# Reordering of the sample-attention chunks on PE and DVE, and of the page, cross-attention key and value loads on the SP and Pool queues

A Trainium2 kernel in raw Bass, reviewed for correctness before it was run.

## The reference

~~~python
import math
import jax
import jax.numpy as jnp
from jax import lax
import numpy as np
D_MODEL = 2048
BATCH = 1
SEQ = 256
DEPTH = 2
DEC_BATCH = 8
DEC_SEQ = 1
PAST_LEN = 1024
PAGE_SIZE = 128
CONV_CH = 1024
CONV_WIDTH = 31
CONV_STATE = CONV_WIDTH - 1
MLA_HEADS = 8
QK_NOPE = 128
QK_ROPE = 64
V_DIM = 128
MLA_WIDTH = MLA_HEADS * V_DIM
Q_LORA = 512
KV_LORA = 256
MLA_SCALE = (QK_NOPE + QK_ROPE) ** -0.5
ROPE_BASE = 10000.0
Q_BLOCK = 128
MIX_WIDTH = CONV_CH + MLA_WIDTH
IN_SPLITS = (CONV_CH, CONV_CH, CONV_CH, Q_LORA, KV_LORA, QK_ROPE, MLA_WIDTH)
IN_COLS = 3 * CONV_CH + Q_LORA + KV_LORA + QK_ROPE + MLA_WIDTH
N_MEM = 256
MEM_HEADS = 4
MEM_HEAD_DIM = 128
MEM_WIDTH = MEM_HEADS * MEM_HEAD_DIM
MEM_SCALE = MEM_HEAD_DIM ** -0.5
EPS = 1e-6
kernel_name = "hymba_conformer_mla_memxattn_step"
def rms_norm(x, g):
    xf = x.astype(jnp.float32)
    y = xf * lax.rsqrt(jnp.mean(xf * xf, axis=-1, keepdims=True) + EPS)
    return (y * g.astype(jnp.float32)).astype(x.dtype)
def layer_norm(x, g, b):
    xf = x.astype(jnp.float32)
    mu = jnp.mean(xf, axis=-1, keepdims=True)
    var = jnp.mean(jnp.square(xf - mu), axis=-1, keepdims=True)
    y = (xf - mu) * lax.rsqrt(var + EPS)
    return (y * g.astype(jnp.float32) + b.astype(jnp.float32)).astype(x.dtype)
def rope(x, pos):
    half = QK_ROPE // 2
    inv_freq = ROPE_BASE ** (-jnp.arange(half, dtype=jnp.float32) / half)
    ang = pos.astype(jnp.float32)[:, None] * inv_freq[None, :]
    ang = ang.reshape((ang.shape[0],) + (1,) * (x.ndim - 3) + (half,))
    cos, sin = jnp.cos(ang), jnp.sin(ang)
    xf = x.astype(jnp.float32)
    x1, x2 = xf[..., :half], xf[..., half:]
    return jnp.concatenate([x1 * cos - x2 * sin, x2 * cos + x1 * sin], axis=-1).astype(x.dtype)
def split_in_proj(hn, w_in):
    proj = jnp.einsum("bsd,dc->bsc", hn, w_in)
    idx = np.cumsum(IN_SPLITS)[:-1].tolist()
    return jnp.split(proj, idx, axis=-1)
def causal_depthwise_conv(u_ext, w, b):
    out = lax.conv_general_dilated(
        u_ext, w[:, None, :].astype(u_ext.dtype), window_strides=(1,), padding="VALID",
        dimension_numbers=("NWC", "WIO", "NWC"), feature_group_count=CONV_CH)
    return out + b.astype(out.dtype)
def mla_prompt_attention(q_nope, q_pe, c_kv, k_pe, w_uk, w_uv):
    bsz, s_len = c_kv.shape[:2]
    k_nope = jnp.einsum("bsr,rhe->bshe", c_kv, w_uk)
    v = jnp.einsum("bsr,rhe->bshe", c_kv, w_uv)
    n_blk = s_len // Q_BLOCK
    qn = q_nope.reshape(bsz, n_blk, Q_BLOCK, MLA_HEADS, QK_NOPE).transpose(1, 0, 2, 3, 4)
    qp = q_pe.reshape(bsz, n_blk, Q_BLOCK, MLA_HEADS, QK_ROPE).transpose(1, 0, 2, 3, 4)
    starts = jnp.arange(n_blk, dtype=jnp.int32) * Q_BLOCK
    key_pos = jnp.arange(s_len, dtype=jnp.int32)
    def block(args):
        qn_b, qp_b, start = args
        s = (jnp.einsum("bqhe,bkhe->bhqk", qn_b, k_nope)
             + jnp.einsum("bqhe,bke->bhqk", qp_b, k_pe)).astype(jnp.float32) * MLA_SCALE
        q_pos = start + jnp.arange(Q_BLOCK, dtype=jnp.int32)
        s = jnp.where(key_pos[None, :] <= q_pos[:, None], s, -jnp.inf)
        p = jax.nn.softmax(s, axis=-1).astype(v.dtype)
        return jnp.einsum("bhqk,bkhe->bqhe", p, v)
    out = lax.map(block, (qn, qp, starts))
    return out.transpose(1, 0, 2, 3, 4).reshape(bsz, s_len, MLA_WIDTH)
def mla_sample_attention(q_nope, q_pe, c_new, kpe_new, c_past, kpe_past, w_uk, w_uv):
    bsz, t_len = c_new.shape[:2]
    p_len = c_past.shape[1]
    q_lat = jnp.einsum("bqhe,rhe->bqhr", q_nope, w_uk)
    s_past = (jnp.einsum("bqhr,bkr->bhqk", q_lat, c_past)
              + jnp.einsum("bqhe,bke->bhqk", q_pe, kpe_past)).astype(jnp.float32)
    s_new = (jnp.einsum("bqhr,bkr->bhqk", q_lat, c_new)
             + jnp.einsum("bqhe,bke->bhqk", q_pe, kpe_new)).astype(jnp.float32)
    causal = jnp.tril(jnp.ones((t_len, t_len), dtype=bool))
    s_new = jnp.where(causal, s_new, -jnp.inf)
    s = jnp.concatenate([s_past, s_new], axis=-1) * MLA_SCALE
    p = jax.nn.softmax(s, axis=-1).astype(c_new.dtype)
    o_lat = (jnp.einsum("bhqk,bkr->bqhr", p[..., :p_len], c_past)
             + jnp.einsum("bhqk,bkr->bqhr", p[..., p_len:], c_new))
    o = jnp.einsum("bqhr,rhe->bqhe", o_lat, w_uv)
    return o.reshape(bsz, t_len, MLA_WIDTH)
def mixer_sublayer(x, pos, conv_ctx, lp, past):
    hn = rms_norm(x, lp["norm_mix_pre"])
    a, b_glu, g_conv, q_lat, kv_lat, k_pe, g_mla = split_in_proj(hn, lp["w_in"])
    u = a * jax.nn.sigmoid(b_glu)
    u_ext = jnp.concatenate([conv_ctx.astype(u.dtype), u], axis=1)
    conv_y = causal_depthwise_conv(u_ext, lp["conv_w"], lp["conv_b"])
    conv_out = jax.nn.silu(layer_norm(conv_y, lp["conv_ln_g"], lp["conv_ln_b"])) * jax.nn.silu(g_conv)
    q = jnp.einsum("bsr,rhe->bshe", rms_norm(q_lat, lp["q_norm_g"]), lp["w_uq"])
    q_nope, q_pe = q[..., :QK_NOPE], rope(q[..., QK_NOPE:], pos)
    c_kv = rms_norm(kv_lat, lp["kv_norm_g"])
    k_pe = rope(k_pe, pos)
    if past is None:
        attn = mla_prompt_attention(q_nope, q_pe, c_kv, k_pe, lp["w_uk"], lp["w_uv"])
    else:
        attn = mla_sample_attention(q_nope, q_pe, c_kv, k_pe, past[0], past[1], lp["w_uk"], lp["w_uv"])
    mla_out = attn * jax.nn.silu(g_mla)
    y = jnp.einsum("bsc,cd->bsd", jnp.concatenate([conv_out, mla_out], axis=-1), lp["w_out"])
    x = x + rms_norm(y, lp["norm_mix_post"])
    return x, c_kv, k_pe, u_ext[:, -CONV_STATE:]
def memory_kv(mem, lp):
    mn = rms_norm(mem, lp["norm_mem"])
    mem_k = jnp.einsum("bmd,dhe->bmhe", mn, lp["w_mk"])
    mem_v = jnp.einsum("bmd,dhe->bmhe", mn, lp["w_mv"])
    return mem_k, mem_v
def cross_sublayer(x, mem_k, mem_v, lp):
    hn = rms_norm(x, lp["norm_x_pre"])
    q = jnp.einsum("bsd,dhe->bshe", hn, lp["w_xq"])
    s = jnp.einsum("bshe,bmhe->bhsm", q, mem_k).astype(jnp.float32) * MEM_SCALE
    p = jax.nn.softmax(s, axis=-1).astype(mem_v.dtype)
    o = jnp.einsum("bhsm,bmhe->bshe", p, mem_v)
    y = jnp.einsum("bshe,hed->bsd", o, lp["w_xo"])
    return x + rms_norm(y, lp["norm_x_post"])
def setup_inputs(seed: int = 0) -> dict:
    key = jax.random.key(seed)
    keys = iter(list(jax.random.split(key, 40)))
    n_pages = PAST_LEN // PAGE_SIZE
    n_phys_pages = (DEC_BATCH * n_pages * 5) // 4
    def normal(shape, scale=1.0):
        return scale * jax.random.normal(next(keys), shape, jnp.float32)
    def gain(shape):
        return 1.0 + 0.01 * jax.random.normal(next(keys), shape, jnp.float32)
    page_table = jax.random.permutation(next(keys), n_phys_pages)[: DEC_BATCH * n_pages]
    page_table = page_table.reshape(DEC_BATCH, n_pages).astype(jnp.int32)
    return {
        "x_prompt": normal((BATCH, SEQ, D_MODEL)),
        "x_sample": normal((DEC_BATCH, DEC_SEQ, D_MODEL)),
        "mem_prompt": normal((BATCH, N_MEM, D_MODEL)),
        "cache_kv_latent": normal((n_phys_pages, DEPTH, PAGE_SIZE, KV_LORA)),
        "cache_k_rope": normal((n_phys_pages, DEPTH, PAGE_SIZE, QK_ROPE)),
        "state_conv": normal((DEC_BATCH, DEPTH, CONV_STATE, CONV_CH), 0.5),
        "cache_mem_k": normal((DEC_BATCH, DEPTH, N_MEM, MEM_HEADS, MEM_HEAD_DIM)),
        "cache_mem_v": normal((DEC_BATCH, DEPTH, N_MEM, MEM_HEADS, MEM_HEAD_DIM)),
        "page_table": page_table,
        "norm_mix_pre": gain((DEPTH, D_MODEL)),
        "w_in": normal((DEPTH, D_MODEL, IN_COLS), D_MODEL ** -0.5),
        "conv_w": normal((DEPTH, CONV_WIDTH, CONV_CH), CONV_WIDTH ** -0.5),
        "conv_b": normal((DEPTH, CONV_CH), 0.01),
        "conv_ln_g": gain((DEPTH, CONV_CH)),
        "conv_ln_b": normal((DEPTH, CONV_CH), 0.01),
        "q_norm_g": gain((DEPTH, Q_LORA)),
        "w_uq": normal((DEPTH, Q_LORA, MLA_HEADS, QK_NOPE + QK_ROPE), Q_LORA ** -0.5),
        "kv_norm_g": gain((DEPTH, KV_LORA)),
        "w_uk": normal((DEPTH, KV_LORA, MLA_HEADS, QK_NOPE), KV_LORA ** -0.5),
        "w_uv": normal((DEPTH, KV_LORA, MLA_HEADS, V_DIM), KV_LORA ** -0.5),
        "w_out": normal((DEPTH, MIX_WIDTH, D_MODEL), MIX_WIDTH ** -0.5),
        "norm_mix_post": gain((DEPTH, D_MODEL)),
        "norm_x_pre": gain((DEPTH, D_MODEL)),
        "norm_mem": gain((DEPTH, D_MODEL)),
        "w_xq": normal((DEPTH, D_MODEL, MEM_HEADS, MEM_HEAD_DIM), D_MODEL ** -0.5),
        "w_mk": normal((DEPTH, D_MODEL, MEM_HEADS, MEM_HEAD_DIM), D_MODEL ** -0.5),
        "w_mv": normal((DEPTH, D_MODEL, MEM_HEADS, MEM_HEAD_DIM), D_MODEL ** -0.5),
        "w_xo": normal((DEPTH, MEM_HEADS, MEM_HEAD_DIM, D_MODEL), MEM_WIDTH ** -0.5),
        "norm_x_post": gain((DEPTH, D_MODEL)),
    }
def reference(x_prompt, x_sample, mem_prompt, cache_kv_latent, cache_k_rope, state_conv,
              cache_mem_k, cache_mem_v, page_table,
              norm_mix_pre, w_in, conv_w, conv_b, conv_ln_g, conv_ln_b, q_norm_g, w_uq,
              kv_norm_g, w_uk, w_uv, w_out, norm_mix_post, norm_x_pre, norm_mem,
              w_xq, w_mk, w_mv, w_xo, norm_x_post):
    b_p, s_p = x_prompt.shape[:2]
    b_s, t_s = x_sample.shape[:2]
    n_pages = page_table.shape[1]
    past_len = n_pages * PAGE_SIZE
    pos_p = jnp.arange(s_p, dtype=jnp.int32)
    pos_s = past_len + jnp.arange(t_s, dtype=jnp.int32)
    zero_ctx = jnp.zeros((b_p, CONV_STATE, CONV_CH), x_prompt.dtype)
    xp, xs = x_prompt, x_sample
    lat_p, kpe_p, conv_p, mk_p, mv_p = [], [], [], [], []
    lat_s, kpe_s, conv_s = [], [], []
    for l in range(DEPTH):
        lp = {
            "norm_mix_pre": norm_mix_pre[l], "w_in": w_in[l], "conv_w": conv_w[l],
            "conv_b": conv_b[l], "conv_ln_g": conv_ln_g[l], "conv_ln_b": conv_ln_b[l],
            "q_norm_g": q_norm_g[l], "w_uq": w_uq[l], "kv_norm_g": kv_norm_g[l],
            "w_uk": w_uk[l], "w_uv": w_uv[l], "w_out": w_out[l],
            "norm_mix_post": norm_mix_post[l], "norm_x_pre": norm_x_pre[l],
            "norm_mem": norm_mem[l], "w_xq": w_xq[l], "w_mk": w_mk[l], "w_mv": w_mv[l],
            "w_xo": w_xo[l], "norm_x_post": norm_x_post[l],
        }
        xp, c_kv, k_pe, conv_state = mixer_sublayer(xp, pos_p, zero_ctx, lp, None)
        mem_k, mem_v = memory_kv(mem_prompt, lp)
        xp = cross_sublayer(xp, mem_k, mem_v, lp)
        lat_p.append(c_kv)
        kpe_p.append(k_pe)
        conv_p.append(conv_state)
        mk_p.append(mem_k)
        mv_p.append(mem_v)
        c_past = cache_kv_latent[page_table, l].reshape(b_s, past_len, KV_LORA)
        kpe_past = cache_k_rope[page_table, l].reshape(b_s, past_len, QK_ROPE)
        xs, c_kv, k_pe, conv_state = mixer_sublayer(xs, pos_s, state_conv[:, l], lp, (c_past, kpe_past))
        xs = cross_sublayer(xs, cache_mem_k[:, l], cache_mem_v[:, l], lp)
        lat_s.append(c_kv)
        kpe_s.append(k_pe)
        conv_s.append(conv_state)
    y_prompt = xp
    y_sample = xs
    new_kv_latent_prompt = jnp.stack(lat_p, axis=1)
    new_k_rope_prompt = jnp.stack(kpe_p, axis=1)
    new_conv_prompt = jnp.stack(conv_p, axis=1)
    new_mem_k_prompt = jnp.stack(mk_p, axis=1)
    new_mem_v_prompt = jnp.stack(mv_p, axis=1)
    new_kv_latent_sample = jnp.stack(lat_s, axis=1)
    new_k_rope_sample = jnp.stack(kpe_s, axis=1)
    new_conv_sample = jnp.stack(conv_s, axis=1)
    return (y_prompt, y_sample, new_kv_latent_prompt, new_k_rope_prompt, new_conv_prompt,
            new_mem_k_prompt, new_mem_v_prompt, new_kv_latent_sample, new_k_rope_sample,
            new_conv_sample)
_drawn_inputs = setup_inputs
def setup_inputs(seed=0):
    import zlib
    import numpy as np
    out = dict(_drawn_inputs(seed))
    spreads = {}
    factors = {'norm_mix_pre': 3.941,
     'conv_b': 3.281,
     'conv_ln_g': 5.68,
     'conv_ln_b': 6.259,
     'q_norm_g': 8.0,
     'kv_norm_g': 5.828,
     'norm_mix_post': 6.006,
     'norm_x_pre': 7.425,
     'norm_mem': 4.857,
     'norm_x_post': 6.895}
    for name, (base, spread) in spreads.items():
        noise = np.random.default_rng([zlib.crc32(name.encode()), seed]).standard_normal(out[name].shape)
        drawn = base * np.exp(spread * noise) if base else spread * noise
        out[name] = jnp.asarray(drawn.astype(out[name].dtype))
    for name, factor in factors.items():
        out[name] = (out[name] * factor).astype(out[name].dtype)
    return out
~~~

## The kernel before

This version passed the check below.

Parts that the change does not touch are left out, as marked.

~~~python
import numpy as np
import concourse.bass as bass
from concourse import mybir
F32 = mybir.dt.float32
F32R = mybir.dt.float32r
I32 = mybir.dt.int32
ALU = mybir.AluOpType
ACT = mybir.ActivationFunctionType
AX = mybir.AxisListType.X
ds = bass.ds
P = 128
D = 2048
KC = D // P
TP = 256
NB = 8
T = TP + NB
L = 2
PAGE, NPAGE = 128, 8
NPHYS = 80
CONV_CH, CW = 1024, 31
CS = CW - 1
CC = CONV_CH // P
H, DN, DR, DV = 8, 128, 64, 128
QL, KVL = 512, 256
SCALE = float((DN + DR) ** -0.5)
NM, MH, MD = 256, 4, 128
MSCALE = float(MD ** -0.5)
EPS = 1e-6
NEG = -1.0e30
COL_A, COL_B, COL_G = 0, CONV_CH, 2 * CONV_CH
COL_Q = 3 * CONV_CH
COL_KV = COL_Q + QL
COL_KPE = COL_KV + KVL
COL_GM = COL_KPE + DR
G_MIX, G_POST, G_XPRE, G_MEM, G_XPOST, C_B, LN_G, LN_B, G_Q, G_KV = 0, 16, 32, 48, 64, 80, 88, 96, 104, 108
NPAR = 110
NU = 72
NG = 84
U_KPE, U_HEAD, U_MK, U_OUT, U_MV, U_XQ, U_XO = 6, 8, 40, 44, 60, 64, 68
NST = 2
CHAIN_LAYER = 341
class Count:
    def __init__(self, nc, name, n, first=0):
        self.sem, self.n, self.first = nc.alloc_semaphore(name), n, first
    def at(self, l, k):
        return l * self.n + (k + self.first)
class Chain:
    def __init__(self, nc, eng, name, n):
        self.eng, self.sem, self.n, self.k, self.l = eng, nc.alloc_semaphore(name), n, 0, 0
# ... lines 50 to 55 left out
NP = NB // 2
PR = 32 + NB
QUADS, NCH = NB // 4, 8
PP = 2
KEYS = PP * PAGE
def build(nc, A, O):
    def sb(name, shape, dt=F32):
        return nc.alloc_sbuf_tensor(name, shape, dt)
# ... lines 64 to 97 left out
    OL = sb("OL", [P, 2, H, NB])
    SGD = sb("SGD", [P, H, NB])
    UT = sb("UT", [P, CC, CS + NB])
# ... lines 101 to 103 left out
    ABYTES = KC * T * 4
    BASE = (nc.sbuf_base + 31) // 32 * 32
# ... lines 106 to 110 left out
    M = W + 42016
    HALF = ABYTES // 2
# ... lines 113 to 148 left out
    pTS = at("pTS", [P, 384], W + 35424)
    wukT = [at(f"wukT{g}", [P, 256], o) for g, o in enumerate((W + 36960, W + 24256, B1 + 15 * T * 4, B0 + 15 * T * 4))]
    qlS = at("qlS", [96 + NB, KVL], W + 36960)
    qn8 = at("qn8", [P, 4, NB], W + 28544)
    kpO = at("kpO", [P, 2, DR], W + 29184)
    wuv = at("wuv", [P, 2, 2, DV], W + 38496)
    CPO = ((W, W + 4096), (W + 10240, W + 14336), (M, M + 8704))
    KRO = (W + 8192, W + 18432, M + 4096)
    cp = [[at(f"cp{e}_{pp}", [P, 4, KVL], CPO[e][pp]) for pp in range(PP)] for e in range(3)]
    kr = [at(f"kr{e}", [P, PP, 4, DR], KRO[e]) for e in range(3)]
    KT = at("KT", [P, 2, 4, KEYS], W + 30336)
# ... lines 160 to 171 left out
    HFX = [at(f"HFX{e}", [P, CC, T], (B0, B1)[e]) for e in range(2)]
# ... lines 173 to 179 left out
    R = 96 + NB
    KTO = (W + 21120, W + 25216, M + 4096, M + 8192, A0, A0 + 4096, A0 + 8192, A0 + 12288)
    Kt = [at(f"Kt{b}", [P, 2, MH * MD], KTO[b]) for b in range(NB)]
    KTB = [at(f"KTB{e}", [P, 2, 16, 32], o) for e, o in enumerate((A0 + 16384, A0 + 20480, W + 37632, W + 33536, B1 + 8192, B1 + 12288))]
    sX = [at(f"sX{e}", [P, 2, NM], A0 + 24576 + 2048 * e) for e in range(2)]
    pX = [at(f"pX{e}", [P, 2, TP], A0 + 28672 + 2048 * e) for e in range(2)]
    VTO = KTO[0:4] + (B0 + MH * T * 4, B0 + MH * T * 4 + 4096, M, B0 + MH * T * 4 + 8192)
# ... lines 187 to 195 left out
    def bank(name):
        return nc.alloc_psum_tensor(name, [P, 512], F32)
    U = [bank("U0"), bank("U1")]
    ST = bank("ST")
    HAB = nc.alloc_psum_tensor("HAB", [P, 1024], F32)
    HA, HB = HAB[:, 0:512], HAB[:, 512:1024]
    HC, HD, HE = (bank(n) for n in ("HC", "HD", "HE"))
    allbanks = [U[0], U[1], ST, HA, HB, HC, HD, HE]
    def S(name):
        return nc.alloc_semaphore(name)
# ... lines 206 to 211 left out
    stage_full = [S(f"stage_full{s}") for s in range(NST)]
    split_hi = C("split_hi", NU, NST)
    split_lo = C("split_lo", NU, NST)
    unit_done = C("unit_done", NU, 2)
# ... lines 216 to 261 left out
    km_load = [S(f"km_load{e}") for e in range(4)]
    vm_load = S("vm_load")
    m_zero = C("m_zero", 2)
    xs_mm, xm_rdy, xex, xp_rdy, xT_mm, xT_ev, xv_mm, xv_ev = (
        C(n, MH) for n in ("xs_mm", "xm_rdy", "xex", "xp_rdy", "xT_mm", "xT_ev", "xv_mm", "xv_ev"))
    kb_rdy, ys_mm = C("kb_rdy", NB), C("ys_mm", NB)
    qm_rdy, yex, yo_ev = (C(n, 1) for n in ("qm_rdy", "yex", "yo_ev"))
    ym_dve, ym_pe = C("ym_dve", 3), C("ym_pe", 3)
    YM_BIAS, YM_PROBS, YM_RECIP = 1, 2, 3
    YM_QUERY, YM_KEYS, YM_SUM = 1, 2, 3
# ... lines 272 to 305 left out
    state_s = A["state_conv"].rearrange("b l s c -> s (b l) c")
    def load_pages(eng, l, n, hf):
        q, g, e = n // 4, n % 4, n % 3
        slots = [(j, pp) for j in (2 * hf, 2 * hf + 1) for pp in range(PP)]
# ... lines 310 to 343 left out
    block = nc.Block()
    ctx = block.__enter__()
    @block.sync
    def _(sp):
        sp.dma_start(ident[:, :], A["c_ident"]).then_inc(ident_load, 16)
        x_d = A["x_prompt"].rearrange("a (t p) d -> p (a t) d", p=P)
        def load_x(q):
            w = slice(512 * q, 512 * q + 512)
            sp.dma_start(xN[:, :, w], x_d[:, :, w]).then_inc(x_load[q], 16)
        def load_first(j):
            sp.dma_start(stage[:, j, :].rearrange("p (k n) -> p k n", n=P), w_in[:, 0:KC, COL_KV + P * j:COL_KV + P * (j + 1)]
                         ).then_inc(stage_full[j], 16)
        load_x(0)
        sp.dma_start(xsN[:, :], A["x_sample"].rearrange("b s d -> (b s) d")).then_inc(mem_load, 16)
        load_x(1)
        load_first(0)
        load_x(2)
        load_x(3)
        load_first(1)
        for c in credited:
            sp.sem_inc(c.sem, c.first)
        def load(l, u, s, dst, src):
            sp.wait_ge(split_hi.sem, split_hi.at(l, u - NST + 1))
            sp.wait_ge(split_lo.sem, split_lo.at(l, u - NST + 1))
            sp.dma_start(dst, src).then_inc(stage_full[s], 16)
        def block_of(s, n=P):
            return stage[:, s, 0:KC * n].rearrange("p (k n) -> p k n", n=n)
        for l in range(L):
            for j in range(6):
                col = COL_KV + P * j if j < 2 else COL_Q + P * (j - 2)
                if l or j >= NST:
                    load(l, j, j % NST, block_of(j % NST), w_in[:, ds(l * KC, KC), col:col + P])
            for j in range(2):
                dst = stage[:, j, 0:8 * DR].rearrange("p (k n) -> p k n", n=DR)
                load(l, U_KPE + j, j, dst, w_in[:, ds(l * KC + 8 * j, 8), COL_KPE:COL_KPE + DR])
            for j, (col, h) in enumerate(head_units):
                load(l, U_HEAD + j, j % NST, block_of(j % NST), w_in[:, ds(l * KC, KC), col + h * P:col + (h + 1) * P])
            def load_mk(j):
                load(l, U_MK + j, j % NST, block_of(j % NST), w_mk[:, ds(l * KC, KC), P * j:P * (j + 1)])
            def load_out(j):
                load(l, U_OUT + j, j % NST, block_of(j % NST), w_out[:, ds(l * KC, KC), j * P:(j + 1) * P])
            load_mk(0)
            load_mk(1)
            if l == 0:
                sp.wait_ge(const_load, 16 * 12)
            load_pages(sp, l, 0, 0)
            load_pages(sp, l, 1, 0)
            load_mk(2)
            load_pages(sp, l, 2, 0)
            load_pages(sp, l, 3, 0)
            load_mk(3)
            load_pages(sp, l, 4, 0)
            load_pages(sp, l, 5, 0)
            load_pages(sp, l, 6, 0)
            load_out(0)
            load_pages(sp, l, 7, 0)
            load_out(1)
            load_out(2)
            load_out(3)
            sp.dma_start(O["convs"][:, l, 0:CS - 1, :], A["state_conv"][:, l, 1:CS, :]).then_inc(st_shift, 16)
            with sp.Fori(0, 3) as i:
                for j in range(4):
                    load(l, U_OUT + 4 + j + i * 4, j % NST, block_of(j % NST),
                         w_out[:, ds(l * KC, KC), ds(i * 512 + (512 + j * P), P)])
            for j in range(4):
                load(l, U_MV + j, j % NST, block_of(j % NST), w_mv[:, ds(l * KC, KC), P * j:P * (j + 1)])
            for j in range(4):
                load(l, U_XQ + j, j % NST, block_of(j % NST), w_xq[:, ds(l * KC, KC), P * j:P * (j + 1)])
            for j in range(4):
                if j == 1:
                    sp.wait_ge(vm_load, l * (16 * NB) + 16 * NB)
                load(l, U_XO + j, j % NST, stage[:, j % NST, :].rearrange("p (k n) -> p k n", n=512),
                     w_xo[:, ds(l * MH, MH), 512 * j:512 * (j + 1)])
        y_d = O["yp"].rearrange("a (t p) d -> p (a t) d", p=P)
        for i in range(8):
            q, t = i // 2, i % 2
            sp.wait_ge(fin_dve, 9 + i + (2 if i >= 2 else 0))
            sp.dma_start(y_d[:, t, 512 * q:512 * q + 512], yR[t][:, 512 * q:512 * q + 512]).then_inc(st_y, 16)
        sp.wait_ge(fin_act, 4)
        sp.dma_start(O["ys"].rearrange("b s d -> (b s) d"), ysN[:, :]).then_inc(st_y, 16)
        sp.wait_ge(st_y, 16 * 9)
        sp.wait_ge(st_shift, 16 * L)
    @block.gpsimd
    def _(pool):
        pool.wait_ge(setup_done, 1)
        for b in range(NB):
            q, j = b // 4, b % 4
            pool.dma_start(dmask[32 * j:32 * j + NB, q * NB:(q + 1) * NB],
                           A["c_dmask"][32 * (j % 2):32 * (j % 2) + NB, (b // 2) * NB:(b // 2 + 1) * NB]
                           ).then_inc(const_load, 16)
        pool.dma_start(ptab[:, :], A["page_table"].rearrange("(a b) g -> a (b g)", a=1)).then_inc(const_load, 16)
        for l in range(L):
            wait_apart(pool, unit_done.sem, unit_done.at(l, 2))
            for b in range(NB):
                t = b // 4
                pool.dma_start(ctxN[30 * (b % 4):30 * (b % 4) + 30, t, :],
                               state_s[:, ds(l + L * b, 1), :].rearrange("s a c -> s (a c)")).then_inc(ctx_load, 16)
            def load_up(i, done):
                wait_apart(pool, kv_mm.sem, kv_mm.at(l, done))
                for e in range(2):
                    col = i * 2 * (DN + DR) + e * (DN + DR)
                    pool.dma_start(wuqN[:, :, e, :], w_uq[:, ds(l * 4, 4), ds(col, DN)]).then_inc(wu_load, 16)
# ... lines 446 to 449 left out
                pool.dma_start(wuv[:, :, :, :].rearrange("p k a b -> p k (a b)"),
                               w_uv[:, ds(l * 2, 2), ds(i * 2 * DV, 2 * DV)]).then_inc(wu_load, 16)
            wait_apart(pool, unit_done.sem, unit_done.at(l, 4 if l else 5))
            if l == 0:
                for e in range(L):
                    pool.dma_start(cwN[e][:, :], A["conv_w"][e]).then_inc(taps_load, 16)
                for t, n in ((cosT, "c_cos"), (sinT, "c_sin"), (cmask, "c_mask")):
                    pool.dma_start(t[:, :], A[n]).then_inc(const_load, 16)
                pool.wait_ge(const_load, 16 * 12)
            load_up(0, 0)
            wait_apart(pool, kvt_ev.sem, kvt_ev.at(l, 1))
            pool.dma_start(latp_d[:, ds(l * 2, 2), :], kvO[:, :, :]).then_inc(st_lat, 16)
            for i in range(3):
                if i < 2:
                    wait_apart(pool, unit_done.sem, unit_done.at(l, U_HEAD + 2 + 2 * i))
                    pool.dma_start(memN[i][:, :], A["mem_prompt"].rearrange("a (t p) d -> p (a t) d", p=P)[:, i, :]
                                   ).then_inc(mem_row, 16)
                load_up(i + 1, i * 2 + 2)
            load_pages(pool, l, 0, 1)
            load_pages(pool, l, 1, 1)
            wait_apart(pool, ut_ev.sem, ut_ev.at(l, 2))
            pool.dma_start(convp_d[:, ds(l, 1), :].rearrange("s a c -> s (a c)"), uT[0:CS, :]).then_inc(st_conv, 16)
            pool.dma_start(convs_d[:, ds(l * CS + CS - 1, 1), :].rearrange("b a c -> b (a c)"), uT[CS:CS + NB, :]
                           ).then_inc(st_conv, 16)
            wait_apart(pool, kvt_ev.sem, kvt_ev.at(l, 3))
            pool.dma_start(kpep_d[:, ds(l * 2, 2), :], kpO[:, :, :]).then_inc(st_lat, 16)
            pool.dma_start(lats_d[:, ds(l, 1), :].rearrange("b a r -> b (a r)"), cnew[:, :]).then_inc(st_lat, 16)
            pool.dma_start(kpes_d[:, ds(l, 1), :].rearrange("b a r -> b (a r)"), kpn[:, :]).then_inc(st_lat, 16)
            for n in range(2, NCH):
                load_pages(pool, l, n, 1)
            wait_apart(pool, do_mm.sem, do_mm.at(l, 6))
            for c in range(2):
                pool.dma_start(wuvD[c][:, :], w_uv[:, ds(l * 2 + c, 1), :].rearrange("p a n -> p (a n)")
                               ).then_inc(wuvD_load, 16)
            def store_rows(s):
                wait_apart(pool, mt_ev.sem, mt_ev.at(l, s + 1))
                if s < MH:
                    pool.dma_start(mkp_d[:, ds(l * 2, 2), s * MD:(s + 1) * MD], mkN[:, s % 2, :, :]).then_inc(st_mk[s % 2], 16)
                else:
                    h = s - MH
                    pool.dma_start(mvp_d[:, ds(l * 2, 2), h * MD:(h + 1) * MD], mvN[:, :, h, :]).then_inc(st_mk[s % 2], 16)
            def load_keys(b):
                pool.dma_start(Kt[b][:, :, :], mk_d[:, ds(l * 2 + b * 2 * L, 2), :]).then_inc(km_load[b // 2], 16)
            def load_values(b):
                pool.dma_start(Vt[b][:, :, :], mv_d[:, ds(l * 2 + b * 2 * L, 2), :]).then_inc(vm_load, 16)
            wait_apart(pool, stat.sem, stat.at(l, 6))
            for s in range(2 * MH - 1):
                store_rows(s)
                if s in (0, 2, 4, 5):
                    load_keys((0, 2, 4, 5).index(s))
            store_rows(2 * MH - 1)
            load_values(6)
            pool.wait_ge(x_upd.sem, x_upd.at(l, 4))
            wait_apart(pool, stat.sem, stat.at(l, 7))
            nc.gpsimd.memset(qm[:, :, :, :, :], 0.0).then_inc(m_zero.sem, 1)
            for b in range(4, 6):
                load_keys(b)
            for b in range(2):
                wait_apart(pool, kb_rdy.sem, kb_rdy.at(l, b + 1))
                load_values(b)
            wait_apart(pool, split_hi.sem, split_hi.at(l, U_XQ + 4))
            for b in range(6, NB):
                load_keys(b)
            for b in range(2, 4):
                wait_apart(pool, kb_rdy.sem, kb_rdy.at(l, b + 1))
                load_values(b)
            wait_apart(pool, unit_done.sem, unit_done.at(l, U_XQ + 4))
            nc.gpsimd.memset(pm[:, :, :, :, :], 0.0).then_inc(m_zero.sem, 1)
            for b in (4, 5, 7):
                load_values(b)
        pool.wait_ge(st_lat, 16 * 4 * L)
        pool.wait_ge(st_conv, 16 * 2 * L)
        for e in range(2):
            pool.wait_ge(st_mk[e], 16 * 4 * L)
    @block.tensor
    def _(pe):
        mm, tr = nc.tensor.matmul, nc.tensor.transpose
        pe.wait_ge(ident_load, 16)
        pe.wait_ge(setup_done, 1)
        def x_columns(t, q, bk):
            for c in range(4):
                k = 4 * q + c
                last = tr(bk[:, c * P:(c + 1) * P], xN[:, t, k * P:(k + 1) * P], ident[:, :])
            last.then_inc(pro_mm, 1)
        pe.wait_ge(x_load[0], 16)
        x_columns(0, 0, U[0])
        x_columns(1, 0, U[1])
        pe.wait_ge(mem_load, 16)
        for c in range(KC):
            last = tr(HA[:, c * NB:(c + 1) * NB], xsN[:, c * P:(c + 1) * P], ident[0:NB, 0:NB])
        last.then_inc(pro_mm, 1)
        pe.wait_ge(mix_load, 16)
        tr(HE[:, 0:KC], prow[0:KC, 0, :], ident[0:KC, 0:KC]).then_inc(pro_mm, 1)
        pe.wait_ge(x_load[1], 16)
        x_columns(0, 1, HB)
        x_columns(1, 1, HC)
        pe.wait_ge(x_load[2], 16)
        x_columns(0, 2, HD)
        x_columns(1, 2, ST)
        pe.wait_ge(x_load[3], 16)
        pe.wait_ge(pro_dve, 2)
        x_columns(0, 3, HA)
        pe.wait_ge(pro_dve, 3)
        x_columns(1, 3, HB)
        pe.wait_ge(row_load, 16 * 9)
        pe.wait_ge(pro_act, 2)
        for l in range(L):
            o = KC + l * NPAR
            last = tr(HE[:, o:o + NPAR], prow[:, l, :], ident[0:NPAR, 0:NPAR])
        last.then_inc(pro_mm, 1)
        def row_factors():
            pe.wait_ge(row_diag, 1)
            for t in range(2):
                mm(ST[:, t * P:(t + 1) * P], ones[:, :], diag[:, t * P:(t + 1) * P], start=True, stop=True)
            mm(ST[:, TP:T], ones[0:NB, :], diag[0:NB, TP:T], start=True, stop=True).then_inc(stat.sem, 1)
        def tap_columns():
            pe.wait_ge(taps_load, 16 * L)
            for l in range(L):
                for c in range(CC):
# ... lines 569 to 571 left out
        for l in range(L):
# ... lines 573 to 601 left out
            def sums(n, tiles, prev, waits):
                pe.wait_ge(std.sem, std.at(l, prev))
                for k, x in enumerate(tiles):
                    waits(k)
                    last = mm(ST[:, 0:T], ones[:, :], x, start=(k == 0), stop=(k == len(tiles) - 1))
                last.then_inc(stat.sem, 1)
            def group(tiles, first, last_):
                for j, x in enumerate(tiles):
                    last = mm(ST[32 * j:32 * j + 32, 0:T], ones[:, 0:32], x, start=first, stop=last_)
                return last
# ... lines 612 to 735 left out
            for h in range(H - 1):
# ... lines 737 to 746 left out
                head_values(h)
            def keys(n, k):
                e = n % 3
                if k == 0:
# ... lines 751 to 787 left out
            def probs(n):
# ... lines 789 to 796 left out
                last.then_inc(dpT_mm.sem, 1)
            def values(n):
                e, g = n % 3, n % 4
                pe.wait_ge(dpT_ev.sem, dpT_ev.at(l, n + 1))
# ... lines 801 to 848 left out
            unit(U_MK - 1, 1, Ah, Al)
            latent_turns(1)
            head_turns(H - 1)
            pe.wait_ge(mem_scl, l + 1)
            memory_columns(0)
            wait_apart(pe, ql_ev.sem, ql_ev.at(l, 4))
            for c in range(2):
                tr(HD[0:NB, c * P:(c + 1) * P], kvT[:, c, TP:T], ident[:, :])
            for t in range(2):
                tr(HD[:, 256 + t * DR:256 + (t + 1) * DR], kpeT[0:DR, t * P:(t + 1) * P], ident[0:DR, 0:DR])
            tr(HD[0:NB, 384:384 + DR], kpeT[0:DR, TP:T], ident[0:DR, 0:DR]).then_inc(kvt_mm.sem, 1)
            head_values(H - 1)
            keys(0, 0)
            keys(0, 1)
            memory_columns(1)
            keys(0, 2)
            keys(0, 3)
            keys(0, 4)
            memory_columns(2)
            pe.wait_ge(conv_done.sem, conv_done.at(l, H))
            group([convY[:, c, :] for c in range(4)], True, False)
            group([convY[:, c, :] for c in range(4, CC)], False, True).then_inc(part_mm.sem, 1)
            pe.wait_ge(mf_rdy.sem, mf_rdy.at(l, H))
            pe.wait_ge(kvt_ev.sem, kvt_ev.at(l, 3))
            scores(0)
            memory_columns(3)
            keys(1, 0)
            keys(1, 1)
            memory_columns(4)
            combine(4, 3)
            keys(1, 2)
            memory_columns(5)
            keys(1, 3)
            memory_columns(6)
            keys(1, 4)
            memory_columns(7)
            probs(0)
            scores(1)
            mk(0)
            values(0)
            mk(1)
            def chunk(n, first, second, early=lambda: None, between=lambda: None, late=lambda: None):
                keys(n, 0)
                keys(n, 1)
                for i in first:
                    mk(i)
                early()
                probs(n - 1)
                keys(n, 2)
                keys(n, 3)
                for i in second:
                    mk(i)
                between()
                keys(n, 4)
                late()
                values(n - 1)
                scores(n)
            def both_squares():
                squares_sum(0)
                squares_sum(1)
            def out_part(j, k0, k1, ready=False):
                for k in range(k0, k1):
                    if j == 0 and k < CC:
                        pe.wait_ge(ln_lo.sem, ln_lo.at(l, k + 1))
                    part(U_OUT + j, j, Bhi[:, :, :], Blo[:, :, :], k, k + 1, ready=ready)
            pe.wait_ge(mean_rdy.sem, mean_rdy.at(l, 1))
            chunk(2, (2,), (3, 4), late=both_squares)
            chunk(3, (5,), (6, 7), early=lambda: combine(5, 4))
            chunk(4, (8,), (9,))
            chunk(5, (10,), (11,), early=lambda: outputs(0))
            chunk(6, (12,), (13,))
            chunk(7, (14, 15), (), between=lambda: out_part(0, 0, 3))
            out_part(0, 3, 5)
            out_part(1, 0, 3)
            probs(NCH - 1)
            out_part(1, 3, 5)
            values(NCH - 1)
            out_part(0, 5, CC)
            outputs(1)
            out_part(1, 5, 6)
            kt_wait(pe, l, NCH - 1, 3)
            pe.wait_ge(doT_ev.sem, doT_ev.at(l, 2))
            pe.wait_ge(wuvD_load, l * 32 + 32)
            for i in range(2):
                for c in range(2):
                    for g in range(4):
                        h = 4 * i + g
                        last = mm(HA[32 * g:32 * g + NB, i * DV:(i + 1) * DV], OL[:, c, h, :],
                                  wuvD[c][:, h * DV:(h + 1) * DV], start=(c == 0), stop=(c == 1))
            last.then_inc(o8_mm.sem, 1)
            out_part(1, 6, 7)
            pe.wait_ge(mfd_hi.sem, mfd_hi.at(l, 1))
            for i in range(2):
                last = tr(HA[:, 256 + i * P:256 + i * P + R], oR[0:R, i * DV:(i + 1) * DV], ident[0:R, 0:R])
            last.then_inc(o8_mm.sem, 1)
            out_part(1, 7, CC)
            pe.wait_ge(mlo.sem, mlo.at(l, H))
            pe.wait_ge(mfd_lo.sem, mfd_lo.at(l, 1))
            out_part(0, CC, KC)
            out_part(1, CC, KC)
            pe.wait_ge(mfd_lo.sem, mfd_lo.at(l, 2))
            pe.wait_ge(u_evac.sem, u_evac.at(l, U_OUT + 1))
            out_part(2, 0, 8, ready=True)
            pe.wait_ge(split_lo.sem, split_lo.at(l, U_OUT + 3))
            out_part(2, 8, KC, ready=True)
            out_part(3, 0, KC)
# ... lines 955 to 965 left out
            MB = (Ahi[:, :, 0:NM], Alo[:, :, 0:NM])
# ... lines 967 to 980 left out
            for q in range(4):
                pe.wait_ge(h_lo.sem, h_lo.at(l, 9 + q))
                part(U_XQ, 0, Bhi[:, :, :], Blo[:, :, :], 4 * q, 4 * q + 4)
                if q == 0:
                    mem_rows(7)
# ... lines 986 to 989 left out
            def x_scores(h):
                pe.wait_ge(u_evac.sem, u_evac.at(l, U_XQ + h + 1))
                if h >= 2:
                    pe.wait_ge(xex.sem, xex.at(l, h - 1))
# ... lines 994 to 1014 left out
            XB = (Bhi[:, :, :], Blo[:, :, :])
# ... lines 1016 to 1022 left out
            def y_scores(b):
                pe.wait_ge(kb_rdy.sem, kb_rdy.at(l, b + 1))
                if b == 0:
                    pe.wait_ge(qm_rdy.sem, qm_rdy.at(l, 1))
# ... lines 1027 to 1031 left out
                last.then_inc(ys_mm.sem, 1)
            part(U_XQ + 1, 1, *XB, 0, 4)
            combine(7, 5)
            part(U_XQ + 1, 1, *XB, 4, KC)
            pe.wait_ge(mt_ev.sem, mt_ev.at(l, 7))
            part(U_XQ + 2, 2, *XB, 0, 8, bk=HC)
            x_scores(0)
            part(U_XQ + 2, 2, *XB, 8, KC, bk=HC)
            x_scores(1)
            part(U_XQ + 3, 3, *XB, 0, 8)
            x_transposes(0)
            part(U_XQ + 3, 3, *XB, 8, KC)
            x_values(0)
            y_queries()
# ... lines 1046 to 1070 left out
            pe.wait_ge(ym_dve.sem, ym_dve.at(l, YM_PROBS))
            pe.wait_ge(vm_load, l * (16 * NB) + 16 * NB)
            for b in range(NB):
                for t in range(2):
# ... lines 1075 to 1139 left out
    def _(act):
        A_ = nc.scalar.activation
# ... lines 1142 to 1178 left out
        for l in range(L):
            def hi(u, par2, part=None, half=None, ll=l, first=None):
# ... lines 1181 to 1193 left out
                else:
                    dst = whi[:, s, 0:8 * P].rearrange("p (k a n) -> p k a n", a=2, n=DR)
                    ins = copy(dst[:, :, 0, :], stage[:, s, 0:8 * DR].rearrange("p (k n) -> p k n", n=DR))
                ins.then_inc(split_hi.sem, 1)
            def step(u, n):
                act.wait_ge(unit_done.sem, unit_done.at(l, u + 1))
# ... lines 1200 to 1600 left out
            for h in range(MH):
                step(U_XQ + h, h)
                if h == 0:
                    partial(l, 5)
                if h < 3:
                    hi(U_XQ + h + 2, h)
                if h == 0:
                    root(stat.at(l, 7), l, rsq.at(l, 5), 1.0 / (32 * D))
# ... lines 1609 to 1666 left out
    def _(dve):
        V = nc.vector
# ... lines 1669 to 1682 left out
        for l in range(L):
            ch.l, ch.k = l, 0
            def lo(u, par2, part=None, ll=l):
                s = par2 % 2
                dve.wait_ge(split_hi.sem, split_hi.at(ll, u + 1))
                if part is None:
                    ins = V.tensor_tensor(wlo[:, s, :], stage[:, s, :], whi[:, s, :].bitcast(F32), ALU.subtract)
# ... lines 1690 to 1973 left out
            def d_probs(n):
# ... lines 1975 to 1979 left out
                ins.then_inc(dpT_ev.sem, 1)
            def d_out(n):
                g, e = n % 4, n % 2
                dve.wait_ge(do_mm.sem, do_mm.at(l, n + 1))
# ... lines 1984 to 1986 left out
                else:
# ... lines 1988 to 1993 left out
                    V.scalar_tensor_tensor(oR[:, :], oR[:, :], smD[:, e, 5:6], HE[:, 0:KVL], ALU.mult, ALU.add
                                           ).then_inc(do_ev.sem, 1)
            def d_norm(q):
                ch.wait()
                ch.step(V.reciprocal(smD[:, 1, 4:5], smD[:, 1, 7:8]))
# ... lines 1999 to 2027 left out
                dve.wait_ge(mean_rdy.sem, mean_rdy.at(l, 1))
                V.tensor_tensor(convY[:, :, :], convY[:, :, :], bc(rs[:, :].unsqueeze(1), [P, CC, T]), ALU.add
                                ).then_inc(yc_rdy.sem, 1)
            def scale_half(i):
                dve.wait_ge(ycsq.sem, ycsq.at(l, 2))
                c4 = slice(4 * i, 4 * i + 4)
                V.tensor_tensor(convY[:, c4, :], convY[:, c4, :], bc(rs[:, :].unsqueeze(1), [P, 4, T]), ALU.mult
                                ).then_inc(z_rdy.sem, 1)
            query_rope(H - 1)
            taps(H - 1, 19, CW)
            taps_end(H - 1)
            dve.wait_ge(conv_done.sem, conv_done.at(l, H))
            ch.step(V.tensor_copy(QPt[DR:2 * DR, 1::2, :], QPt[0:DR, 1::2, :]))
            head_max(H - 1)
            head_latent(1)
            V.memset(QPt[0:DR, 1::2, :], 0.0).then_inc(qp_both.sem, 1)
            head_recip(H - 1)
            lo(U_MK, 0)
            conv_gate(H - 1, U_MK - 1)
            latent_columns(1)
            head_gate(H - 1, U_MK)
            mem_lower(0)
            head_lower(H - 1)
            kt_evac(0, 1)
            mem_lower(1)
            kt_evac(0, 3)
            mem_lower(2)
            d_max(0)
            mem_lower(3)
            kt_evac(1, 1)
            mem_lower(4)
            kt_evac(1, 3)
            mem_lower(5)
            mem_lower(6)
            d_probs(0)
            mem_lower(7)
            mean_off()
            d_max(1)
            centre()
            d_out(0)
            lo(U_MK + 1, 1)
            kt_evac(2, 1)
            d_probs(1)
            kt_evac(2, 3)
            d_out(1)
            d_max(2)
            kt_evac(3, 1)
            lo(U_MK + 2, 0)
            d_probs(2)
            kt_evac(3, 3)
            recip(4)
            scale_half(0)
            d_out(2)
            d_max(3)
            kt_evac(4, 1)
            scale_half(1)
            d_probs(3)
            kt_evac(4, 3)
            ln_silu(0)
            lo(U_MK + 3, 1)
            d_out(3)
            d_max(4)
            d_norm(0)
            kt_evac(5, 1)
            d_latent(0)
            ln_silu(1)
            d_probs(4)
            kt_evac(5, 3)
            ln_silu(2)
            ln_silu(3)
            ln_low(0)
            ln_low(1)
            d_out(4)
            d_max(5)
            kt_evac(6, 1)
            ln_silu(4)
            d_probs(5)
            kt_evac(6, 3)
            lo(U_MK + 4, 0)
            d_out(5)
            d_max(6)
            kt_evac(7, 1)
            ln_low(2)
            ln_silu(5)
            d_probs(6)
            kt_evac(7, 3)
            ln_low(3)
            ln_low(4)
            lo(U_MK + 5, 1)
            d_out(6)
            d_max(7)
            ln_silu(6)
            ln_low(5)
            ln_silu(7)
            d_probs(7)
            ln_low(6)
            ln_low(7)
            d_out(7)
            d_norm(1)
            d_latent(1)
            dve.wait_ge(o8_mm.sem, o8_mm.at(l, 2))
            V.tensor_tensor(mfd[:, :, :], HA[:, 256:512].rearrange("p (h x) -> p h x", x=32)[:, :, 0:NB], SGD[:, :, :],
                            ALU.mult).then_inc(mfd_rdy.sem, 1)
            dve.wait_ge(mfd_hi.sem, mfd_hi.at(l, 2))
            V.tensor_tensor(Blo[:, CC:KC, TP:T], mfd[:, :, :], Bhi[:, CC:KC, TP:T].bitcast(F32), ALU.subtract
                            ).then_inc(mfd_lo.sem, 1)
            def add_squares(half, m):
                dve.wait_ge(u_evac.sem, u_evac.at(l, (U_OUT, U_XO)[half] + m + 1))
                if m > 1:
                    dve.wait_ge(ssq_add.sem, ssq_add.at(l, 14 * half + m - 1))
                V.tensor_tensor(ssq[:, :], ssq[:, :] if m > 1 else sqt[:, 0, :], sqt[:, m % 4, :], ALU.add
                                ).then_inc(ssq_add.sem, 1)
            dve.wait_ge(mfd_hi.sem, mfd_hi.at(l, 3))
            V.tensor_tensor(wlo[:, 0, 0:D // 2], stage[:, 0, 0:D // 2], whi[:, 0, 0:D // 2].bitcast(F32), ALU.subtract
                            ).then_inc(mfd_lo.sem, 1)
            dve.wait_ge(split_hi.sem, split_hi.at(l, U_OUT + 3))
            V.tensor_tensor(wlo[:, 0, D // 2:D], stage[:, 0, D // 2:D], whi[:, 0, D // 2:D].bitcast(F32), ALU.subtract
                            ).then_inc(split_lo.sem, 1)
            for m in range(15):
                if m:
                    lo(U_OUT + m + 2, m)
                    add_squares(0, m)
            def residual(n, q):
                c4 = slice(4 * q, 4 * q + 4)
                ch.step(V.tensor_tensor(yg[:, c4, :], yg[:, c4, :], bc(rs[:, :].unsqueeze(1), [P, 4, T]), ALU.mult))
                ch.wait()
                V.tensor_tensor(xT[:, c4, :], xT[:, c4, :], yg[:, c4, :], ALU.add).then_inc(x_upd.sem, 1)
            dve.wait_ge(u_evac.sem, u_evac.at(l, U_MV))
            recip(5)
            lo(U_MV + 1, 1)
            residual(0, 0)
            lo(U_MV + 2, 0)
            residual(0, 1)
            raw_lower(8, 0, Blo, Bhi, G_XPRE)
            lo(U_MV + 3, 1)
            residual(0, 2)
            raw_lower(8, 1, Blo, Bhi, G_XPRE)
            lo(U_MV + 4, 0)
            residual(0, 3)
            raw_lower(8, 2, Blo, Bhi, G_XPRE)
            raw_lower(8, 3, Blo, Bhi, G_XPRE)
            lo(U_MV + 5, 1)
            def x_query(h):
                dve.wait_ge(unit_done.sem, unit_done.at(l, U_XQ + h + 1))
                V.tensor_tensor(qX[:, h, :], (HC if h == 2 else U[h % 2])[:, 0:T], rs[:, :], ALU.mult).then_inc(u_evac.sem, 1)
            def next_lower(q):
# ... lines 2174 to 2196 left out
            def key_blocks(b):
# ... lines 2198 to 2203 left out
                V.transpose(key_slot(b)[:, :, :, :].rearrange("p t c a -> p (t c a)"),
                            Kt[b][:, :, :].rearrange("p t n -> p (t n)")).then_inc(kb_rdy.sem, 1)
            def x_out(h):
                dve.wait_ge(xo_hi.sem, xo_hi.at(l, h + 1 + h // 3))
                V.tensor_tensor(XOlo[:, h, 0:TP], HE[:, 0:TP], XOhi[:, h, 0:TP].bitcast(F32), ALU.subtract
                                ).then_inc(xv_ev.sem, 1)
            lo(U_XQ + 2, 0)
            recip(6)
            x_query(0)
# ... lines 2213 to 2215 left out
            key_blocks(0)
            lo(U_XQ + 3, 1)
            x_max(0)
            key_blocks(1)
            x_norm(0)
            x_query(2)
            x_max(1)
            lo(U_XQ + 4, 0)
            x_norm(1)
            key_blocks(2)
# ... lines 2226 to 2300 left out
_OUTS = [("yp", (1, TP, D)), ("ys", (NB, 1, D)), ("latp", (1, L, TP, KVL)), ("kpep", (1, L, TP, DR)),
# ... lines 2302 to 2323 left out
def kernel(**inputs):
# ... lines 2325 to 2328 left out
    ins = {k: nc.dram_tensor("in_" + k, v.shape, mybir.dt.from_np(v.dtype), kind="ExternalInput").ap()
           for k, v in arrays.items()}
    outs = {k: nc.dram_tensor("out_" + k, shape, F32, kind="ExternalOutput").ap() for k, shape in _OUTS}
# ... lines 2332 to 2335 left out
~~~

## The change

The change shortens the decode-attention pipeline and smooths DMA traffic around it. On PE, `values(n - 1)` and `keys(n, 4)` run before the second group of memory-key matmuls, and DVE takes `d_out(2)` to `d_out(6)` earlier to match. Page chunk 4 is fetched before the last memory-key weight block. Pool fetches cross-attention keys 4 to 7 as soon as their space is free, and paces the value loads with waits on `vm_load` so that only a few are in flight at once.

~~~diff
--- before.py
+++ after.py
@@ -390,10 +390,10 @@
             load_pages(sp, l, 1, 0)
             load_mk(2)
             load_pages(sp, l, 2, 0)
             load_pages(sp, l, 3, 0)
+            load_pages(sp, l, 4, 0)
             load_mk(3)
-            load_pages(sp, l, 4, 0)
             load_pages(sp, l, 5, 0)
             load_pages(sp, l, 6, 0)
             load_out(0)
             load_pages(sp, l, 7, 0)
@@ -496,27 +496,27 @@
             for s in range(2 * MH - 1):
                 store_rows(s)
                 if s in (0, 2, 4, 5):
                     load_keys((0, 2, 4, 5).index(s))
+                if s == 6:
+                    load_keys(4)
+                    load_keys(5)
             store_rows(2 * MH - 1)
-            load_values(6)
+            load_keys(6)
+            load_keys(7)
             pool.wait_ge(x_upd.sem, x_upd.at(l, 4))
             wait_apart(pool, stat.sem, stat.at(l, 7))
             nc.gpsimd.memset(qm[:, :, :, :, :], 0.0).then_inc(m_zero.sem, 1)
-            for b in range(4, 6):
-                load_keys(b)
-            for b in range(2):
+            load_values(6)
+            for b in range(4):
                 wait_apart(pool, kb_rdy.sem, kb_rdy.at(l, b + 1))
-                load_values(b)
-            wait_apart(pool, split_hi.sem, split_hi.at(l, U_XQ + 4))
-            for b in range(6, NB):
-                load_keys(b)
-            for b in range(2, 4):
-                wait_apart(pool, kb_rdy.sem, kb_rdy.at(l, b + 1))
+                if b >= 2:
+                    wait_apart(pool, vm_load, l * (16 * NB) + 16 * (b - 1))
                 load_values(b)
             wait_apart(pool, unit_done.sem, unit_done.at(l, U_XQ + 4))
             nc.gpsimd.memset(pm[:, :, :, :, :], 0.0).then_inc(m_zero.sem, 1)
-            for b in (4, 5, 7):
+            for k, b in enumerate((4, 5, 7)):
+                wait_apart(pool, vm_load, l * (16 * NB) + 16 * (k + 4))
                 load_values(b)
         pool.wait_ge(st_lat, 16 * 4 * L)
         pool.wait_ge(st_conv, 16 * 2 * L)
         for e in range(2):
@@ -895,14 +895,14 @@
                 early()
                 probs(n - 1)
                 keys(n, 2)
                 keys(n, 3)
+                values(n - 1)
+                keys(n, 4)
                 for i in second:
                     mk(i)
                 between()
-                keys(n, 4)
                 late()
-                values(n - 1)
                 scores(n)
             def both_squares():
                 squares_sum(0)
                 squares_sum(1)
@@ -2074,48 +2074,48 @@
             kt_evac(3, 1)
             lo(U_MK + 2, 0)
             d_probs(2)
             kt_evac(3, 3)
+            d_out(2)
             recip(4)
             scale_half(0)
-            d_out(2)
             d_max(3)
             kt_evac(4, 1)
             scale_half(1)
             d_probs(3)
             kt_evac(4, 3)
+            d_out(3)
+            d_norm(0)
             ln_silu(0)
             lo(U_MK + 3, 1)
-            d_out(3)
             d_max(4)
-            d_norm(0)
             kt_evac(5, 1)
             d_latent(0)
             ln_silu(1)
             d_probs(4)
             kt_evac(5, 3)
             ln_silu(2)
+            d_out(4)
             ln_silu(3)
             ln_low(0)
             ln_low(1)
-            d_out(4)
             d_max(5)
             kt_evac(6, 1)
             ln_silu(4)
             d_probs(5)
             kt_evac(6, 3)
+            d_out(5)
             lo(U_MK + 4, 0)
-            d_out(5)
             d_max(6)
             kt_evac(7, 1)
             ln_low(2)
             ln_silu(5)
             d_probs(6)
             kt_evac(7, 3)
             ln_low(3)
+            d_out(6)
             ln_low(4)
             lo(U_MK + 5, 1)
-            d_out(6)
             d_max(7)
             ln_silu(6)
             ln_low(5)
             ln_silu(7)
~~~

## The check

The check is the build for the chip, then a run in the instruction-level simulator with its race detector on. The run must end, and the outputs must be finite and agree with the reference within bounds. The ways it can end:

A. it passes
B. a data race: two accesses to the same memory (SBUF, PSUM or DRAM) that nothing orders, a PSUM bank conflict among them
C. a semaphore race: a wait that different increments can meet, or an increment or clear that is not ordered with a wait and can change what the wait sees
D. deadlock or hang: instructions wait on each other for ever, whether the build finds the cycle, the simulator stops, or the run times out
E. NaN or inf turns up in an output or on the way
F. wrong values: finite, but they differ from the reference by more than the check allows
G. a read of memory that was never written or still holds another tile's data, or an access out of bounds
H. the build refuses the kernel: no space, an operand or instruction that the hardware rules do not allow, or a check of the builder such as low-precision accumulation
I. the chip stops the program with an error

## The review, before the run

**Value-load pacing on `vm_load` (least trusted).** All eight `load_values` of a layer increment the one semaphore `vm_load` by 16. Before the change, the visible waits on it (SP and PE) were for the full `l * (16 * NB) + 16 * NB`, which only all eight loads can meet.

The new waits are partial. With l = 0:
- Pool issues values 6, 0 and 1, and then at b = 2 waits for 16 with up to 48 outstanding.
- At b = 3 it waits for 32 with four loads issued.
- After the `pm` memset it waits for 64, 80 and 96 with five, six and seven loads issued.

Nothing confirms that load 6 finished before loads 0 and 1 were issued. `kb_rdy` orders key blocks, not value loads. Load 0 or load 1 can therefore supply the first 16 as well as load 6 can, or the sixteen engine increments can be a mixture. The Trainium skill, "DMA: Bandwidth & Descriptors", says DMAs have no FIFO completion and that in-flight transfers sharing a semaphore make an intermediate count meaningless.

No data depends on these waits, because the consumers still wait for 128. The values would be right, but the wait itself is ambiguous. Elsewhere the kernel avoids this pattern with `x_load[q]`, `stage_full[s]`, `st_mk[s % 2]` and `km_load[b // 2]`. A detector that treats same-queue DMAs as FIFO would accept it; nothing shown supports that.

**Keys 4 to 7 into the A region.** `KTO[4:8]` covers A0 to A0+16384, which appears to hold `Ahi`, read by the U_MV matmuls through `MB`. Keys 4 and 5 now follow `store_rows(6)`, that is `mt_ev` 7, instead of `stat` 7. They cover 8192 bytes, and eight `Ahi` rows take 8 × 264 × 4 = 8448. The move is safe if `mem_rows(6)` comes after at least the first eight k-chunks of U_MV+3. That code is omitted, so some risk of a data race stays. Keys 6 and 7 follow `store_rows(7)`. Its `mem_rows(7)` is issued inside U_XQ, after all U_MV reads, so that is safe for `Ahi`. Another tile placed over that range cannot be excluded from the visible text.

**Value slots.** Values 0 to 3 reuse key slots only after `kb_rdy` b + 1. Value 6 now loads later than before. Values 4, 5 and 7 still follow `unit_done` U_XQ+4. Safe.

**`km_load` counts.** Two keys per semaphore per layer, as before. Safe.

**SP order.** Chunk 4 uses buffer e = 1 and should need the release of chunk 1, from `values(1)`. That step does not need `load_mk(3)`, whose weights are first used by `mk(12)` in chunk 6. `load_mk(3)` needs the splits of U_MK+1, which also come in time. No cycle found.

**PE against DVE.** `values(n - 1)` waits for `dpT_ev` n. DVE gives it in `d_probs(n - 1)`, before `kt_evac(n, 3)` and the moved `d_out`. `d_out(2)` ahead of `recip(4)` needs `values(2)`, which follows `combine(5, 4)`; nothing visible there needs `recip(4)`. In chunk 7, `out_part(0, 0, 3)` needs `ln_low(0)` to `ln_low(2)`, all before `d_out(6)`. No visible cycle.

**ACT order.** ACT is unchanged and mostly omitted. A deadlock would need ACT to wait for a moved `mk` unit before an evacuation that `keys(n, 4)` needs. This is possible but not the natural order.

**DVE state.** Each moved `d_out(n)` still precedes `d_max(n + 1)`, so the alternating `smD` halves keep their order. `d_norm(0)` directly after `d_out(3)` matches the existing `d_out(7)`, `d_norm(1)` pair. `recip(4)` and `scale_half(0)` remain adjacent. The same calls are made, so the chain's step count should not change.

**Numerics and build.** No shape, dtype, operand or accumulation order within a sum changes.

Chances: A 21%, B 10%, C 56%, D 8%, E 1%, F 1%, G 1%, H 1%, I 1%.

Forecast: C.

## The result

The version failed with a semaphore race.

~~~text
SemaphoreRace: Pool (I-3025) waits for semaphore $221 vm_load >= 16, which can be met by Pool (I-3015) (incremented it to 16) and also by Pool (I-3021) (incremented it to 48): on hardware the wait may pass after either.
~~~

## The repair

A later version passed the same check. Against the failing version:

~~~diff
--- before.py
+++ after.py
@@ -254,19 +254,19 @@
     o8_mm, mfd_rdy, mfd_hi, mfd_lo = C("o8_mm", 2), C("mfd_rdy", 1), C("mfd_hi", 3), C("mfd_lo", 2)
     yc_rdy, ycsq, mean_rdy = C("yc_rdy", 1), C("ycsq", 2), C("mean_rdy", 1)
     z_rdy = C("z_rdy", 2)
     ln_act, ln_f, ln_hi, ln_lo = C("ln_act", CC), C("ln_f", CC), C("ln_hi", CC), C("ln_lo", CC)
     sq_last, ssq_add = C("sq_last", 2), C("ssq_add", 28)
     mn_hi, mn_lo = C("mn_hi", KC), C("mn_lo", KC)
     mn_mm = C("mn_mm", 8)
     mt_mm, mt_ev = C("mt_mm", 8), C("mt_ev", 8)
     km_load = [S(f"km_load{e}") for e in range(4)]
-    vm_load = S("vm_load")
+    vm_load = [S(f"vm_load{e}") for e in range(2)]
     m_zero = C("m_zero", 2)
     xs_mm, xm_rdy, xex, xp_rdy, xT_mm, xT_ev, xv_mm, xv_ev = (
         C(n, MH) for n in ("xs_mm", "xm_rdy", "xex", "xp_rdy", "xT_mm", "xT_ev", "xv_mm", "xv_ev"))
     kb_rdy, ys_mm = C("kb_rdy", NB), C("ys_mm", NB)
     qm_rdy, yex, yo_ev = (C(n, 1) for n in ("qm_rdy", "yex", "yo_ev"))
     ym_dve, ym_pe = C("ym_dve", 3), C("ym_pe", 3)
     YM_BIAS, YM_PROBS, YM_RECIP = 1, 2, 3
     YM_QUERY, YM_KEYS, YM_SUM = 1, 2, 3
     xr_rdy = C("xr_rdy", 2)
@@ -405,19 +405,20 @@
                 for j in range(4):
                     load(l, U_OUT + 4 + j + i * 4, j % NST, block_of(j % NST),
                          w_out[:, ds(l * KC, KC), ds(i * 512 + (512 + j * P), P)])
             for j in range(4):
                 load(l, U_MV + j, j % NST, block_of(j % NST), w_mv[:, ds(l * KC, KC), P * j:P * (j + 1)])
             for j in range(4):
                 load(l, U_XQ + j, j % NST, block_of(j % NST), w_xq[:, ds(l * KC, KC), P * j:P * (j + 1)])
             for j in range(4):
                 if j == 1:
-                    sp.wait_ge(vm_load, l * (16 * NB) + 16 * NB)
+                    for e in range(2):
+                        sp.wait_ge(vm_load[e], 64 * (l + 1))
                 load(l, U_XO + j, j % NST, stage[:, j % NST, :].rearrange("p (k n) -> p k n", n=512),
                      w_xo[:, ds(l * MH, MH), 512 * j:512 * (j + 1)])
         y_d = O["yp"].rearrange("a (t p) d -> p (a t) d", p=P)
         for i in range(8):
             q, t = i // 2, i % 2
             sp.wait_ge(fin_dve, 9 + i + (2 if i >= 2 else 0))
             sp.dma_start(y_d[:, t, 512 * q:512 * q + 512], yR[t][:, 512 * q:512 * q + 512]).then_inc(st_y, 16)
         sp.wait_ge(fin_act, 4)
         sp.dma_start(O["ys"].rearrange("b s d -> (b s) d"), ysN[:, :]).then_inc(st_y, 16)
@@ -485,43 +486,42 @@
                 wait_apart(pool, mt_ev.sem, mt_ev.at(l, s + 1))
                 if s < MH:
                     pool.dma_start(mkp_d[:, ds(l * 2, 2), s * MD:(s + 1) * MD], mkN[:, s % 2, :, :]).then_inc(st_mk[s % 2], 16)
                 else:
                     h = s - MH
                     pool.dma_start(mvp_d[:, ds(l * 2, 2), h * MD:(h + 1) * MD], mvN[:, :, h, :]).then_inc(st_mk[s % 2], 16)
             def load_keys(b):
                 pool.dma_start(Kt[b][:, :, :], mk_d[:, ds(l * 2 + b * 2 * L, 2), :]).then_inc(km_load[b // 2], 16)
             def load_values(b):
-                pool.dma_start(Vt[b][:, :, :], mv_d[:, ds(l * 2 + b * 2 * L, 2), :]).then_inc(vm_load, 16)
+                pool.dma_start(Vt[b][:, :, :], mv_d[:, ds(l * 2 + b * 2 * L, 2), :]).then_inc(vm_load[(6, 0, 1, 2, 3, 4, 5, 7).index(b) % 2], 16)
             wait_apart(pool, stat.sem, stat.at(l, 6))
             for s in range(2 * MH - 1):
                 store_rows(s)
                 if s in (0, 2, 4, 5):
                     load_keys((0, 2, 4, 5).index(s))
                 if s == 6:
                     load_keys(4)
                     load_keys(5)
             store_rows(2 * MH - 1)
             load_keys(6)
             load_keys(7)
             pool.wait_ge(x_upd.sem, x_upd.at(l, 4))
             wait_apart(pool, stat.sem, stat.at(l, 7))
             nc.gpsimd.memset(qm[:, :, :, :, :], 0.0).then_inc(m_zero.sem, 1)
             load_values(6)
-            for b in range(4):
-                wait_apart(pool, kb_rdy.sem, kb_rdy.at(l, b + 1))
-                if b >= 2:
-                    wait_apart(pool, vm_load, l * (16 * NB) + 16 * (b - 1))
-                load_values(b)
-            wait_apart(pool, unit_done.sem, unit_done.at(l, U_XQ + 4))
-            nc.gpsimd.memset(pm[:, :, :, :, :], 0.0).then_inc(m_zero.sem, 1)
-            for k, b in enumerate((4, 5, 7)):
-                wait_apart(pool, vm_load, l * (16 * NB) + 16 * (k + 4))
+            for k, b in enumerate((0, 1, 2, 3, 4, 5, 7), 1):
+                if b < 4:
+                    wait_apart(pool, kb_rdy.sem, kb_rdy.at(l, b + 1))
+                if b == 4:
+                    wait_apart(pool, unit_done.sem, unit_done.at(l, U_XQ + 4))
+                    nc.gpsimd.memset(pm[:, :, :, :, :], 0.0).then_inc(m_zero.sem, 1)
+                if k >= 2:
+                    wait_apart(pool, vm_load[k % 2], 16 * (4 * l + k // 2))
                 load_values(b)
         pool.wait_ge(st_lat, 16 * 4 * L)
         pool.wait_ge(st_conv, 16 * 2 * L)
         for e in range(2):
             pool.wait_ge(st_mk[e], 16 * 4 * L)
     @block.tensor
     def _(pe):
         mm, tr = nc.tensor.matmul, nc.tensor.transpose
         pe.wait_ge(ident_load, 16)
@@ -1063,19 +1063,20 @@
             for t in range(2):
                 for i in range(4):
                     last = mm(HC[32 * i:32 * i + 32, 32 * t:32 * t + 32], dX[:, 32 * t:32 * t + 32],
                               ident[:, :].rearrange("p (h i b) -> p i h b", h=MH, i=4)[:, i, :, :], start=True, stop=True)
             last.then_inc(ym_pe.sem, 1)
             for h in range(MH):
                 last = mm(U[1][32 * h:32 * h + NB, P + 2:P + 3], same[:, NB * h:NB * h + NB], sm[:, 9:10], start=True, stop=True)
             last.then_inc(ym_pe.sem, 1)
             pe.wait_ge(ym_dve.sem, ym_dve.at(l, YM_PROBS))
-            pe.wait_ge(vm_load, l * (16 * NB) + 16 * NB)
+            for e in range(2):
+                pe.wait_ge(vm_load[e], 64 * (l + 1))
             for b in range(NB):
                 for t in range(2):
                     for h in range(MH):
                         last = mm(U[0][32 * h:32 * h + NB, 0:MD], pm[:, t, h, b, :], Vt[b][:, t, h * MD:(h + 1) * MD],
                                   start=(b + t == 0), stop=(b == NB - 1 and t == 1))
             last.then_inc(yo_mm.sem, 1)
             x_values(3)
             wait_apart(pe, yo_ev.sem, yo_ev.at(l, 1))
             tr(HC[:, 256:256 + R], doX[:, :], ident[0:R, 0:R]).then_inc(yo_mm.sem, 1)
~~~

## Why

**The fault.** Every `load_values(b)` of a layer increments the one semaphore `vm_load` by 16. The change adds partial waits on it: `wait_apart(pool, vm_load, l * (16 * NB) + 16 * (b - 1))` for b = 2 and 3, and `wait_apart(pool, vm_load, l * (16 * NB) + 16 * (k + 4))` after the `pm` memset. Each asks for less than what has already been issued, so it does not say which loads it is waiting for.

**The message.** A threshold of 16 arises only at l = 0, b = 2, since 0 + 16 * (2 - 1) = 16. By then Pool has issued three value loads: 6, 0 and 1. Together they can bring the count to 48. In the simulated run one load brought it to 16 (I-3015) and another brought it to 48 (I-3021).

Nothing orders the load that reached 48 after the wait. Had it finished first, it would have met the wait by itself. The tool says so: "on hardware the wait may pass after either".

The loops make the same mistake at the other thresholds:

| Point in layer 0 | Loads issued | Count they can reach | Wait asks for |
|---|---|---|---|
| b = 2 | 3 | 48 | 16 |
| b = 3 | 4 | 64 | 32 |
| b = 4 | 5 | 80 | 64 |
| b = 5 | 6 | 96 | 80 |
| b = 7 | 7 | 112 | 96 |

Layer 1 adds 128 to each. The tool names only the first row; the others follow by arithmetic. The version before the change shows no partial wait: the SP and PE waits printed ask for 128 per layer, which only all eight loads can give.

**The repair.** `vm_load = [S(f"vm_load{e}") for e in range(2)]` makes two semaphores. `vm_load[(6, 0, 1, 2, 3, 4, 5, 7).index(b) % 2]` gives them to the loads alternately in issue order. Before issue k, from k = 2 on, Pool runs `wait_apart(pool, vm_load[k % 2], 16 * (4 * l + k // 2))`.

At that moment exactly k // 2 loads of the layer have used that semaphore, so the threshold is everything issued on it so far. Only one load on a semaphore is ever outstanding within a layer, so each wait has one meaning. For example, k = 3 (b = 2) waits for 16 on semaphore 1, where only load 0 has been issued.

The SP and PE waits become `64 * (l + 1)` on both semaphores, four loads of 16 each. Those edits follow from the split and cure nothing separately.

This is a cure: the wait now proves that a particular load has landed. It also tightens the pacing. The new wait at k = 2 holds load 1 until load 6 is done, and no more than two value loads are in flight, where the failing version intended three in its first loop.

**What is unrelated.** The earlier key loads 4 to 7, the move of `load_pages(sp, l, 4, 0)`, the PE order in `chunk` and the moved `d_out` and `d_norm(0)` calls do not appear as edits in the repair. They stand in the version that passed.

**Not settled.** The message does not say which load is I-3015 or I-3021, nor why the load that reached 32 is not named. Removing the partial waits and keeping one semaphore should also clear this error; that is not run.

## On a chip

The ambiguity is real on a chip: the Trainium skill, "DMA: Bandwidth & Descriptors", says DMAs in flight on one semaphore can satisfy an intermediate count before the intended one has landed. In the code shown the harm would be looser pacing rather than wrong values, because PE still waits for the full 128 per layer before reading `Vt`, and slot reuse by the loads behind the partial waits is guarded by `kb_rdy` (2 and 3) and `unit_done` (4, 5 and 7). Whether left-out code leans on the partial waits is not shown.

## The review in hindsight

The review was right and put the fault first. The deciding step was to count issued loads against the threshold: "Pool issues values 6, 0 and 1, and then at b = 2 waits for 16 with up to 48 outstanding." The message repeats those numbers, 16 and 48, at that wait.

Two further steps kept it on the right letter. It asked what ordered load 6 before loads 0 and 1 and rejected the nearest candidate: "`kb_rdy` orders key blocks, not value loads." It also separated the meaning of the wait from the data it might protect: "the values would be right, but the wait itself is ambiguous." That is why wrong values stayed low; the data race it named was for the keys in the A region.

It left open that a detector treating same-queue DMAs as FIFO would accept the waits. The run closes that: the loads all come from Pool and the detector still objects. Its remaining doubts, the keys in the A region and the PE, DVE and ACT order, concern lines that the repair leaves alone and that then passed.

## What to carry to other kernels

When a change adds a wait on a semaphore that several DMAs increment, count what has been issued on it by then. If the threshold is below that total and no other wait orders those transfers, the wait does not name a particular one, even when all of them come from one queue. One way to pace loads with N in flight is N semaphores in rotation, each wait asking for everything issued on its semaphore, as the repair does with two; check also what orders a semaphore's last load of one pass of the loop before its first load of the next. A final wait for the full total does not make earlier partial waits sound.
